# A change to a kernel

A Trainium2 kernel in raw Bass. Each change is traced through the code before it is run; then its result is given, and at the end why.

## The inputs

From the reference program:

~~~python
D_MODEL = 1024
BATCH = 1
SEQ = 256
DEPTH = 1
DEC_BATCH = 8
DEC_SEQ = 1
PAST_LEN = 2048
PAGE_SIZE = 128
HEAD_DIM = 64
D_RWKV = D_MODEL
N_HEADS = D_RWKV // HEAD_DIM
D_DECAY_LORA = 64
D_AAA_LORA = 64
D_GATE_LORA = 128
GN_EPS = 64e-5
D_CONV = D_MODEL
CONV_WIDTH = 31
LN_EPS = 1e-5
N_EXPERTS = 64
N_GROUPS = 8
TOPK_GROUPS = 4
TOP_K = 8
D_EXPERT = 256
D_SHARED = 256
ROUTED_SCALE = 2.5
MOE_BLOCK = 256
RMS_EPS = 1e-6
O_R = 0
O_K = O_R + D_RWKV
O_V = O_K + D_RWKV
O_W = O_V + D_RWKV
O_A = O_W + D_DECAY_LORA
O_G = O_A + D_AAA_LORA
C_RWKV = O_G + D_GATE_LORA
O_GLU = C_RWKV
O_MIX = O_GLU + 2 * D_CONV
C_IN = O_MIX + 2 * D_MODEL
kernel_name = 'rwkv7_conformer_conv_moe_hybrid_step'
~~~

The reference program's inputs, by name, type and shape:

~~~text
x_prompt: float32 [1, 256, 1024]
x_sample: float32 [8, 1, 1024]
state_wkv: float32 [1, 8, 16, 64, 64]
state_shift: float32 [1, 8, 1024]
state_conv: float32 [1, 8, 30, 1024]
norm1_g: float32 [1, 1024]
w_in: float32 [1, 1024, 7424]
mu_shift: float32 [1, 3328]
w0: float32 [1, 1024]
w_decay_up: float32 [1, 64, 1024]
a0: float32 [1, 1024]
a_up: float32 [1, 64, 1024]
g_up: float32 [1, 128, 1024]
k_k: float32 [1, 1024]
k_a: float32 [1, 1024]
r_k: float32 [1, 16, 64]
gn_g: float32 [1, 1024]
gn_b: float32 [1, 1024]
conv_w: float32 [1, 31, 1024]
conv_b: float32 [1, 1024]
cln_g: float32 [1, 1024]
cln_b: float32 [1, 1024]
w_out: float32 [1, 1024, 1024]
norm2_g: float32 [1, 1024]
w_router: float32 [1, 1024, 64]
e_bias: float32 [1, 64]
w_gate: float32 [1, 64, 1024, 256]
w_up: float32 [1, 64, 1024, 256]
w_down: float32 [1, 64, 256, 1024]
ws_gate: float32 [1, 1024, 256]
ws_up: float32 [1, 1024, 256]
ws_down: float32 [1, 256, 1024]
normf_g: float32 [1024]
~~~

## The kernel

This version passes the check below. Parts that the changes do not touch are left out, as marked.

~~~python
import numpy as np
from contextlib import ExitStack
import concourse.bass as bass
from concourse import mybir
F32 = mybir.dt.float32
U32 = mybir.dt.uint32
I32 = mybir.dt.int32
ALU = mybir.AluOpType
ACT = mybir.ActivationFunctionType
AX = mybir.AxisListType
D = 1024
NP = 256
NS = 8
NT = NP + NS
NCOL = NP + 2 * NS
KT = D // 128
NG = 4
CH = 64
# ... lines 19 to 24 stand in the diff
NOROW = 16384
GN_EPS, LN_EPS, RMS_EPS = 64e-5, 1e-5, 1e-6
# ... lines 27 to 78 left out
CONST_ARRAY, CONST_OFF = constants()
NCONST = CONST_ARRAY.shape[1]
def layer_step(nc, A, out, stop=9):
    ctx = ExitStack()
    with ctx:
# ... lines 84 to 87 left out
        class Arena:
            def __init__(self, base, start, end):
                self.base, self.at, self.end = base, start, end
            def take(self, *dims):
                n = int(np.prod(dims))
                ap = self.base[:, self.at:self.at + n]
                self.at += n
                assert self.at <= self.end, (self.at, self.end)
                names = 'abcd'[:len(dims)]
                if len(dims) > 1:
                    ap = ap.rearrange(f"p ({' '.join(names)}) -> p {' '.join(names)}",
                                      **{names[i]: dims[i] for i in range(len(dims))})
                return ap
        TOTAL = 53200
        big = sb("big", [128, TOTAL])
        keep = Arena(big, 0, TOTAL)
        const = keep.take(NCONST)
        K = {k: const[:, a:b] for k, (a, b) in CONST_OFF.items()}
        ident = K['ident']
        xrow0 = keep.at
        xrow = keep.take(3, D)
# ... lines 109 to 113 left out
        stat = keep.take(16)
        front0 = keep.at
        F = Arena(big, front0, TOTAL)
        C = F.take(KT, NCOL)
        GB = F.take(KT, NCOL)
        MA = F.take(KT, NCOL)
# ... lines 120 to 133 left out
        GA = F.take(2, NCOL)
# ... lines 135 to 169 left out
        flat = lambda x: x.rearrange({3: "p a b -> p (a b)", 4: "p a b c -> p (a b c)"}[len(x.shape)])
        junk, shiftrows, convrows = flat(SMT), flat(AR), flat(X1)
        vecrows = flat(X2)[:, 0:128]
        P2 = Arena(big, after_groups0, TOTAL)
        w_out_sb = P2.take(KT, D)
# ... lines 175 to 181 stand in the diff
        ZP, B = ps[0:2], ps[2:8]
        names = """
# ... lines 184 to 191 left out
        S = {n: sem(n) for n in names}
# ... lines 193 to 198 left out
            def note(ins, name):
                cnt[name] = cnt.get(name, 0) + 1
                ins.then_inc(S[name], 1)
            def link(ins, name):
                note(ins, name)
                eng.wait_ge(S[name], cnt[name])
# ... lines 205 to 207 left out
        def wait(eng, name, k):
            if k > 0:
                eng.wait_ge(S[name], k)
# ... lines 211 to 223 left out
        w_in = A['w_in'][0].rearrange("(k p) c -> p k c", p=128)
        halves = ((0, 64), (64, 128))
# ... lines 226 to 235 stand in the diff
        hsh = E.take(2, NT)
        sgs = E.take(2, NT)
        GT = [x[:, j, :] for x in (hsh, sgs) for j in range(2)]
        wr = E.take(KT, NE)
        ebias = E.take(NE)
        sc, rp, MK = (E.take(3, NE) for _ in range(3))
        bibm = E.take(6 * NE)
        bi, bm = (bibm[:, 3 * NE * i:3 * NE * i + 3 * NE].rearrange("p (t e) -> p t e", t=3) for i in range(2))
# ... lines 244 to 250 left out
        posm = E.take(3, NE)
        cntf, cnti = E.take(1), E.take(1).bitcast(I32)
# ... lines 253 to 278 stand in the diff
        hT1 = hT[0].rearrange("p j n -> p (j n)")[:, 0:2 * SLOTS].rearrange("p (j n) -> p j n", j=2)
        for n in """wgu_in wd_in""".split():
            for i in range(NSLOT):
                S[f'{n}{i}'] = sem(f'{n}{i}')
        for i in range(NXE):
# ... lines 284 to 290 stand in the diff
          sc_ready2 grow_in wr_in h2_ready h2std_ready x2_ready x2t_mm x2t_ready rt_mm sc_ready
          mk_ready pos_mm cnt_ready shg_mm shs_ready shh_ready shd_mm shy_ready oh_ready xet_ready h_mm
# ... lines 293 to 295 left out
        def load_item(sp, part, slot, src):
            if part < 2:
                dst, ap = slot_w[slot][0][:, part], src.rearrange("(p k) f -> p k f", k=KT)
            else:
                dst, ap = slot_w[slot][1], src.rearrange("(j p) d -> p j d", p=128)
            sp.dma_start(dst, ap).then_inc(S[('wgu_in', 'wgu_in', 'wd_in')[part] + str(slot)], 16)
        def expert_w(part, e):
            name = ('w_gate', 'w_up', 'w_down')[part]
            if isinstance(e, int):
                return A[name][0, e]
            return A[name][0, bass.ds(e, 1)].rearrange("a r c -> (a r) c")
        def y_stores(b):
# ... lines 308 to 314 stand in the diff
            return ps[(1, 2, 0, 3, 5, 6)[n]] if q == NPAIR - 1 else ps[(1, 2, 0)[n % 3]]
        def moe_sp(sp):
# ... lines 317 to 327 stand in the diff
            sp.dma_start(grow, A['normf_g'].rearrange("(a d) -> a d", a=1).partition_broadcast(128)) \
# ... lines 329 to 347 stand in the diff
                with sp.If(count > SLOTS * c):
                    if c == 1:
                        sp.wait_ge(S['yx_mm'], NPAIR)
                    with sp.Fori(0, NE) as e:
# ... lines 352 to 358 left out
                        for part, name in enumerate(('w_gate', 'w_up', 'w_down')):
# ... lines 360 to 362 left out
                            dst = slot_w[0][0][:, part] if part < 2 else slot_w[0][1]
                            sp.dma_start(dst, ap).then_inc(S['ov_w'], 16)
            for n, t in enumerate(TAIL):
                sp.wait_ge(S['fin_ready'], n + 1)
                dst = out['y_p'][0, 128 * t:128 * t + 128, :] if t < 2 else out['y_s'][:, 0, :]
                sp.dma_start(dst, xrow[0:tile_rows(t), t, :]).then_inc(S['fin_out'], 16)
            sp.wait_ge(S['fin_out'], 48)
        def tile_rows(t):
            return 128 if t < 2 else NS
        def moe_pe(pe, note, mm):
# ... lines 373 to 380 left out
            pe.wait_ge(S['x2t_ready'], 6)
            pe.wait_ge(S['wr_in'], 32)
# ... lines 383 to 419 stand in the diff
                    ins = mm(ps_idx[0:n, col:col + 1], oh[0:r, t, :], K['token'][0:r, t:t + 1], t == 0, t == 2)
                return ins
            def index(q):
                pe.wait_ge(S['oh_ready'], q + 1)
                wait(pe, 'idx_ready', 2 * q)
                note(lists(2 * SLOTS, q % NIX, OH[q % 2]), 'idx_mm')
            def turn(q):
                pe.wait_ge(S[f'gath{q % NXE}'], 16 * (q // NXE + 1))
                if q == NPAIR - 1:
                    pe.wait_ge(S['cb_sum'], 6)
                for h in range(2):
                    wait(pe, 'xet_ready', 2 * q - 1 + h)
# ... lines 432 to 435 left out
            def gate_up(q, k0, k1):
                if k0 == 0:
                    pe.wait_ge(S['xet_ready'], 2 * q + 2)
                    wait(pe, 'hid_ready', q - 1)
                    for e in (2 * q, 2 * q + 1):
                        pe.wait_ge(S[f'wgu_in{e % NSLOT}'], 32 * filled(e))
                bank = ps_gu[q % 2]
# ... lines 443 to 450 left out
            def turn_hidden(q):
                pe.wait_ge(S['hid_ready'], q + 1)
                wait(pe, 'ht_ready', q)
# ... lines 454 to 457 left out
            def down(q):
                pe.wait_ge(S['ht_ready'], q + 1)
                wait(pe, 'ye_act', q)
                wait(pe, 'ye_dve', q)
                for e in (2 * q, 2 * q + 1):
                    pe.wait_ge(S[f'wd_in{e % NSLOT}'], 16 * filled(e))
                for h in range(2):
                    for j in range(2):
                        for x in range(2):
                            lo = SLOTS * x
                            ins = mm(ps_y[h][lo:lo + SLOTS, :], hT[q % 2][:, j, lo:lo + SLOTS],
                                     slot_w[(2 * q + x) % NSLOT][1][:, j, 512 * h:512 * h + 512], j == 0, j == 1)
# ... lines 470 to 475 stand in the diff
                pe.wait_ge(S['idx_ready'], 2 * NPAIR)
                wait(pe, 'g_ready', q - FIRST)
                for t in range(3):
                    r = tile_rows(t)
                    ins = nc.tensor.transpose(ps_idx[:, 128 * t:128 * t + r],
                                              OHg[0:r, t, :, :].rearrange("p x n -> p (x n)"), ident[0:r, 0:r])
                note(ins, 'g_mm')
            def combine(q):
# ... lines 484 to 487 left out
                for n, (t, h) in enumerate(COMB):
                    r = tile_rows(t)
                    i = 6 * (q - FIRST) + n
                    wait(pe, 'cb_sum', 6 * (q - FIRST) if q == NPAIR - 1 else i - 2)
                    note(mm(comb_bank(q, n)[0:r, :], GT[q - FIRST][:, 128 * t:128 * t + r],
                            ye[q % NYE][:, 512 * h:512 * h + 512]), 'cb_mm')
# ... lines 494 to 512 stand in the diff
                    turn(q + 1)
            combine(NPAIR - 2)
            turn_hidden(NPAIR - 1)
            down(NPAIR - 1)
            for c in range(1, MAXPASS):
                with pe.If(count > SLOTS * c):
# ... lines 519 to 547 left out
                    pe.wait_ge(S['ov_act'], 3 * NE * c)
                    pe.wait_ge(S['ov_dve'], 5 * NE * c)
            combine(NPAIR - 1)
# ... lines 551 to 557 stand in the diff
            for t in range(3):
                r = tile_rows(t)
                for h in range(2):
                    act.wait_ge(S['x2t_mm'], 2 * t + h + 1)
                    note(fn(x2T[:, 4 * h:4 * h + 4, 128 * t:128 * t + r],
                            B[2 * t + h][:, :].rearrange("p (k c) -> p k c", k=4)[:, :, 0:r], ACT.Copy), 'x2t_ready')
            act.wait_ge(S['rt_mm'], 1)
# ... lines 565 to 574 stand in the diff
                    if h == 0:
                        wait(act, 'h_mm', q - 1)
                    note(fn(xeT[q % 2][:, 4 * h:4 * h + 4, :].rearrange("p k n -> p (k n)"), ps_x[h][:, :], ACT.Copy),
                         'xet_ready')
            def sigma(q):
                act.wait_ge(S['h_mm'], q + 1)
                wait(act, 'htr_mm', q - 1)
                note(fn(hid[q % 2], ps_gu[q % 2][:, 0:FE], ACT.Sigmoid), 'sig_ready')
            def hidden_turned(q):
                act.wait_ge(S['htr_mm'], q + 1)
                wait(act, 'yx_mm', q - 1)
                note(fn(hT[q % 2].rearrange("p j n -> p (j n)"), ps_ht[:, 0:FE], ACT.Copy), 'ht_ready')
            def store(q):
                act.wait_ge(S['yx_mm'], q + 1)
                if q < FIRST + NYE:
                    wait(act, f'y_out{q % NYE}', 16 * (q // NYE))
                else:
# ... lines 592 to 597 stand in the diff
                if q == NPAIR - 1:
                    store(q - 1)
                sigma(q)
                if q == 4:
                    act.wait_ge(S['cnt_ready'], 1)
# ... lines 603 to 609 left out
            for c in range(1, MAXPASS):
                with act.If(count > SLOTS * c):
                    if c == 1:
                        for b in range(NYE):
                            act.wait_ge(S[f'y_out{b}'], y_stores(b))
                    with act.Fori(0, NE) as e:
# ... lines 616 to 620 left out
                        fn(hid1, ps_gu[0][:, 0:2 * SLOTS], ACT.Sigmoid).then_inc(S['ov_act'], 1)
                        act.wait_ge(S['ov_pe'], 4 * n)
                        fn(ye1[0:SLOTS, 0:512], ps_y[0][0:SLOTS, :], ACT.Copy).then_inc(S['ov_act'], 1)
# ... lines 624 to 628 left out
            for n, t in enumerate(TAIL):
# ... lines 630 to 632 left out
                note(fn(stat[0:r, 3 + t:4 + t], stat[0:r, t:t + 1], ACT.Sqrt, scale=1.0 / D,
                        bias=K['rms_eps'][0:r, :]), 'fin_std')
        def moe_dve(dve, note, link, v):
# ... lines 636 to 651 stand in the diff
                link(v.reciprocal(stat[0:r, 6 + t:7 + t], stat[0:r, 12 + t:13 + t]), chain)
                link(v.scalar_tensor_tensor(
# ... lines 654 to 657 left out
            dve.wait_ge(S['sc_ready2'], 3)
# ... lines 659 to 687 left out
            link(v.reciprocal(den, den), chain)
            link(v.tensor_scalar(den, den, 2.5, None, M), chain)
# ... lines 690 to 699 stand in the diff
                                     K['slot'][:, 0:SLOTS].unsqueeze(1).unsqueeze(1).broadcast_to([128, 3, 2, SLOTS]),
                                     posm[:, :, 2 * q:2 * q + 2].unsqueeze(3).broadcast_to([128, 3, 2, SLOTS]),
                                     ALU.is_equal), 'oh_ready')
            def fetch_rows(q):
                c = slice(q % NIX, q % NIX + 1)
                dve.wait_ge(S['idx_mm'], q + 1)
                if q >= NIX:
                    dve.wait_ge(S[f'gath{(q - NIX) % NXE}'], 16 * ((q - NIX) // NXE + 1))
                    dve.wait_ge(S[f'y_out{q % NYE}'], 16 * ((q - NIX) // NYE + 1))
                note(v.tensor_scalar(idxu[:, c], ps_idx[:, c], float(NOROW), None, AD), 'idx_ready')
# ... lines 710 to 727 stand in the diff
                note(v.tensor_tensor(hid[q % 2], hid[q % 2], ps_gu[q % 2][:, FE:2 * FE], M), 'hid_ready')
            def take(q):
                dve.wait_ge(S['yx_mm'], q + 1)
                if q < FIRST + NYE:
                    wait(dve, f'y_out{q % NYE}', 16 * (q // NYE))
                else:
                    dve.wait_ge(S['cb_mm'], 6 * (q - NYE - FIRST + 1))
                note(v.tensor_copy(ye[q % NYE][:, 512:1024], ps_y[1][:, :]), 'ye_dve')
            def pair(q):
                if q + 3 < NPAIR:
# ... lines 738 to 756 stand in the diff
                                     .broadcast_to([128, 3, 2, SLOTS]),
                                     posm[:, :, 2 * q:2 * q + 2].unsqueeze(3).broadcast_to([128, 3, 2, SLOTS]),
                                     ALU.is_equal), chain)
                note(v.tensor_tensor(OHg, OHg, gate[:, :, 2 * q:2 * q + 2].unsqueeze(3)
                                     .broadcast_to([128, 3, 2, SLOTS]), M), 'og_ready')
# ... lines 762 to 768 stand in the diff
                    dve.wait_ge(S['cb_mm'], i + 1)
                    wait(dve, 'cb_sum', i - 5)
                    x = xrow[0:r, t, 512 * h:512 * h + 512]
                    note(v.tensor_tensor(x, x, comb_bank(q, n)[0:r, :], AD), 'cb_sum')
                    if q == NPAIR - 1 and h == 1:
# ... lines 774 to 792 stand in the diff
            link(v.tensor_tensor(code, code, posm, AD), chain)
# ... lines 794 to 797 left out
            for t in range(3):
                link(v.max(out=code8[:, t, :], in_=code[:, t, :]), chain)
                link(v.tensor_tensor(E8, code[:, t, :].unsqueeze(1).broadcast_to([128, 8, NE]),
                                     code8[:, t, :].unsqueeze(2).broadcast_to([128, 8, NE]), ALU.is_equal), chain)
# ... lines 802 to 813 stand in the diff
                if q == 4:
# ... lines 815 to 817 left out
            for c in range(1, MAXPASS):
                with dve.If(count > SLOTS * c):
                    if c == 1:
                        for b in range(NXE):
                            dve.wait_ge(S[f'gath{b}'], 16 * len(range(b, NPAIR, NXE)))
                        for b in range(NYE):
                            dve.wait_ge(S[f'y_out{b}'], y_stores(b))
# ... lines 825 to 857 left out
        def moe_pool(pool, link, gp):
            def fetch(n, x, col, sem_name):
                pool.indirect_dma_start(out=x[0:n, :], out_offset=None, in_=xg,
# ... lines 861 to 873 stand in the diff
                    pool.wait_ge(S['idx_ready'], 2 * q + 1)
                    wait(pool, 'xtr_mm', 2 * (q - NXE + 1))
                    fetch(2 * SLOTS, xe[q % NXE], q % NIX, f'gath{q % NXE}')
                if i == 4:
                    pool.wait_ge(S['cnt_ready'], 1)
                    count = pool.value_load(cnti[0:1, 0:1])
                if i >= 4 and i - 4 < FIRST:
# ... lines 881 to 885 left out
                    pool.indirect_dma_start(out=yrows[0:PASS, :],
# ... lines 887 to 903 stand in the diff
                        with pool.Fori(0, NE) as e:
# ... lines 905 to 908 left out
            for c in range(1, MAXPASS):
                with pool.If(count > SLOTS * c):
                    with pool.If(count < SLOTS * (c + 1) + 1):
                        pool.wait_ge(S['ov_out'], 16 * NE * c)
                        for t in TAIL:
                            r = tile_rows(t)
                            for j in range(8):
                                pool.indirect_dma_start(
                                    out=back[0:r, t, j, :], out_offset=None, in_=yrows[0:PASS * (c + 1), :],
                                    in_offset=bass.IndirectOffsetOnAxis(ap=rowl[0:r, t, j:j + 1], axis=0),
                                    bounds_check=PASS * (c + 1) - 1, oob_is_err=False) \
                                    .then_inc(S['back_in'], 16)
        @block.sync
        def _(sp):
            sp.dma_start(const, A['const']).then_inc(S['consts_in'], 16)
# ... lines 924 to 973 left out
            for q in range(1 + NSEC * NG):
# ... lines 975 to 978 left out
                if q == 1:
                    sp.dma_start(wlora[0:64, :], A['w_decay_up'][0]).then_inc(S['lora_in'], 16)
                    sp.dma_start(wlora[64:128, :], A['a_up'][0]).then_inc(S['lora_in'], 16)
                    sp.dma_start(wgate, A['g_up'][0]).then_inc(S['lora_in'], 16)
# ... lines 983 to 998 left out
            sp.wait_ge(S['samp_out'], 16 * NS * NG)
            for h in range(2):
# ... lines 1001 to 1009 stand in the diff
            note, link = counted(pe)
            def mm(out_, lhsT, rhs, start=True, stop=True):
                return nc.tensor.matmul(out_, lhsT=lhsT, rhs=rhs, start=start, stop=stop)
# ... lines 1013 to 1049 left out
            def rkv_of_next(g, step):
                if g + 1 < NG:
                    at, end = 3 * step, 3 * step + 3
                    while at < end:
                        k0 = at % KT
# ... lines 1055 to 1065 left out
            for g in range(NG):
# ... lines 1067 to 1108 left out
                def tr_units(src):
                    bank = ring_bank()
# ... lines 1111 to 1113 left out
                def tr_v():
                    bank = ring_bank()
                    for u in range(NU):
                        at = CH * (u % NCH)
                        ins = heads(bank[:, CH * u:CH * u + CH], LZS[g % 2][:, 2, u // NCH, at:at + CH], K['eye_st'])
                    note(ins, 'tr_mm')
                def tr_samples():
                    bank = ring_bank()
# ... lines 1122 to 1125 left out
                def tr_conv_state():
                    pe.wait_ge(scr_in, 16 * (g + 1))
                    bank = ring_bank()
# ... lines 1129 to 1133 left out
                def tr_new_conv():
                    bank = ring_bank()
# ... lines 1136 to 1200 left out
                bank = ring_bank()
# ... lines 1202 to 1205 left out
                bank = ring_bank()
# ... lines 1207 to 1235 left out
                ins = mm(ZP[1][:, 0:NCOL], K['ones'], CS[:, k, :], k == 0, k == KT - 1)
            note(ins, 'cv_mm')
# ... lines 1238 to 1249 stand in the diff
        def _(act):
            note, link = counted(act)
            def fn(out_, in_, f, **kw):
                return nc.scalar.activation(out_, in_, f, **kw)
            act.wait_ge(S['consts_in'], 16)
            act.wait_ge(S['x_in'], 16)
            for t in range(3):
                rows = 128 if t < 2 else NS
# ... lines 1258 to 1297 left out
            for g in range(NG):
# ... lines 1299 to 1318 left out
                def gate_tile(i):
                    act.wait_ge(S['zt_mm'], z0 + i + 1)
                    dst = GA[:, i - 10, :] if i < 12 else GB[:, 2 * g + i - 12, :]
# ... lines 1322 to 1387 left out
        def _(dve):
# ... lines 1389 to 1397 left out
            for t in range(3):
                rows = 128 if t < 2 else NS
# ... lines 1400 to 1420 left out
            for g in range(NG):
# ... lines 1422 to 1491 left out
                bank = lambda i: B[i][:, :].rearrange("p (u n) -> p u n", u=NU)
# ... lines 1493 to 1609 left out
        def _(pool):
# ... lines 1611 to 1664 left out
    A = {n[3:]: nc.dram_tensor(n, a.shape, F32, kind="ExternalInput").ap() for n, a in arrays.items()}
# ... lines 1666 to 1669 left out
~~~

## The check

Each version is built for the chip and then run in the instruction-level simulator with its race detector on. The run must end, and the outputs must be finite and agree with the reference within bounds. A version can fail by a data race, a semaphore race, a deadlock, NaN or inf, wrong values, a read of memory that it has not written, or a refusal by the build. The simulator fills memory that was never written with NaN and refuses most reads of bytes that still belong to an earlier tile. The race detector takes semaphore waits and drains, with what follows from them, as order. Queue order serves between TensorE's matmuls and transposes, except in the row-tile case below; on another engine it does not order a compute instruction's write after an earlier compute instruction's read, whatever the distance. It also counts as data races, when nothing orders them, two engines on one PSUM bank and 32-partition quadrant, reads included; two matmuls from different row tiles of one tiling mode into one bank and quadrant; and two Pool instructions in which different Q7 cores both read or both write the same 16 partitions, the cores being counted from each operand's start partition. A wait on an engine's compute instruction covers its earlier compute instructions. Most reads of SBUF or PSUM bytes last written under another tensor's name are refused, padding included.

## Change 1, to the kernel above

~~~diff
--- before.py
+++ after.py
@@ -19,6 +19,7 @@
 NCH = NP // CH
 NU = 2 * NCH
 CW = 31
+QD = D // 4
 NE, FE = 64, 256
 SLOTS = 64
 MAXPASS = (NT + SLOTS - 1) // SLOTS
@@ -175,7 +176,8 @@
         CD = P2.take(KT, NCOL)
         CS = P2.take(KT, NCOL)
         lnr = P2.take(NCOL)
-        hrow_x = P2.take(3, D)
+        hrow_x = P2.take(2, D)
+        hq_x = P2.take(D // 4)
         qd = [nc.dram_tensor(f"qd{g}", (48, 256), F32).ap() for g in range(NG)]
         od = [nc.dram_tensor(f"od{g}", (128, 16), F32).ap() for g in range(NG)]
         ps = [ctx.enter_context(nc.psum_tensor(f"bank{i}", [128, 512], F32)) for i in range(8)]
@@ -226,10 +228,11 @@
         PASS = NE * SLOTS
         xg = nc.dram_tensor("xg", (NT, D), F32).ap()
         yrows = nc.dram_tensor("yrows", (MAXPASS * PASS, D), F32).ap()
-        NSLOT = 4
+        NSLOT = 5
+        SHARED_SLOT = 3
         NXE, NYE, NIX = 3, 2, 8
         ring0 = TOTAL - NSLOT * 3 * 2048
-        assert P2.at <= ring0, (P2.at, ring0)
+        assert P2.at <= ring0 + 6144, (P2.at, ring0)
         E = Arena(big, front0, ring0)
         x2p = E.take(3, D)
         x2T = E.take(KT, NT)
@@ -253,26 +256,34 @@
         OH = [E.take(3, 2 * SLOTS) for _ in range(2)]
         code, code8, gate8 = E.take(3, NE), E.take(3, 8), E.take(3, 8)
         rowf, rowu = E.take(3, 8), E.take(3, 8).bitcast(U32)
-        gate8e, gate8l, rowl = E.take(3, 8), E.take(3, 8), E.take(3, 8).bitcast(U32)
-        E8 = E.take(8, NE)
+        gate8a, gate8b, gate8l = (E.take(3, 8) for _ in range(3))
+        rowb, rowl = (E.take(3, 8).bitcast(U32) for _ in range(2))
+        E8 = wr
         NPAIR = NE // 2
         NLATE = 4
         FIRST = NPAIR - NLATE
-        early = [x2p[:, i, :] for i in range(3)]
+        HALF = NPAIR // 2
+        TAKE_A, TAKE_B = 3, 8
+        NEB = 3
         xeT = [E.take(KT, 2 * SLOTS) for _ in range(2)]
         hid = [E.take(FE) for _ in range(2)]
         hT = [E.take(2, 2 * SLOTS) for _ in range(2)]
         idxu = E.take(8).bitcast(U32)
         rowsu = E.take(8).bitcast(U32)
         noslot = E.take(8)
-        xe = [E.take(D) for _ in range(NXE)]
+        xe = [x2p[:, i, :] for i in range(NXE)]
         ye = [E.take(D) for _ in range(NYE)]
+        early = [x2T.rearrange("p k n -> p (k n)")[:, D * i:D * i + D] for i in range(2)] + [E.take(D)]
+        shs = ye[1]
         slot_w = []
         for i in range(NSLOT):
-            W_ = Arena(big, ring0 + i * 6144, ring0 + (i + 1) * 6144)
+            at = ring0 + (i + 1) % NSLOT * 6144
+            W_ = Arena(big, at, at + 6144)
             slot_w.append((W_.take(2, KT, FE), W_.take(2, D)))
         back = big[:, ring0:ring0 + 24 * D].rearrange("p (t j d) -> p t j d", t=3, j=8)
         ps_idx, ps_x, ps_gu, ps_ht, ps_y = ps[0], (ps[1], ps[2]), (ps[3], ps[4]), ps[5], (ps[6], ps[7])
+        ps_rt, ps_pos = ps[0], ps[1]
+        ps_sh, ps_sd = (ps[4], ps[5], ps[6], ps[7]), (ps[3], ps[5], ps[6], ps[7], ps[4])
         xe1, ye1, oh1 = xe[0], ye[0], OH[0][:, :, 0:SLOTS]
         xeT1 = xeT[0].rearrange("p k n -> p (k n)")[:, 0:KT * SLOTS].rearrange("p (k n) -> p k n", k=KT)
         hid1 = hid[0][:, 0:2 * SLOTS]
@@ -284,7 +295,7 @@
             S[f'gath{i}'] = sem(f'gath{i}')
         for i in range(NYE):
             S[f'y_out{i}'] = sem(f'y_out{i}')
-        for i in range(3):
+        for i in range(NEB):
             S[f'early_in{i}'] = sem(f'early_in{i}')
         for n in """
           idx_mm idx_ready xtr_mm x2_out ov_gath passed ov_out code_ready sum_ready ov_sum og_ready g_mm g_ready cb_mm cb_sum early_sum back_in ov_pe ov_act ov_dve
@@ -308,7 +319,7 @@
             return 16 * len(range(b, FIRST, NYE))
         TAIL = (0, 2, 1)
         def filled(e):
-            return e // NSLOT + 1 + (e % NSLOT == NSLOT - 1)
+            return e // NSLOT + 1 + (e % NSLOT == SHARED_SLOT)
         COMB = tuple((t, h) for t in TAIL for h in range(2))
         ROW_LIMIT = 2 * SLOTS * FIRST
         def comb_bank(q, n):
@@ -317,11 +328,11 @@
             sp.wait_ge(S['xn_ready'], 3)
             sp.dma_start(grow, A['norm2_g'][0:1, :].partition_broadcast(128)).then_inc(S['grow_in'], 16)
             for part, n in enumerate(('ws_gate', 'ws_up', 'ws_down')):
-                load_item(sp, part, NSLOT - 1, A[n][0])
+                load_item(sp, part, SHARED_SLOT, A[n][0])
             for e in range(3):
                 for part in range(3):
                     load_item(sp, part, e, expert_w(part, e))
-            sp.wait_ge(S['h2_ready'], 6)
+            sp.wait_ge(S['h2_ready'], 8)
             sp.dma_start(wr, A['w_router'][0].rearrange("(p k) e -> p k e", k=KT)).then_inc(S['wr_in'], 16)
             sp.dma_start(ebias, A['e_bias'][0:1, :].partition_broadcast(128)).then_inc(S['wr_in'], 16)
             sp.wait_ge(S['x2_ready'], 3)
@@ -329,19 +340,24 @@
               .then_inc(S['grow_in'], 16)
             sp.dma_start(xg[0:NP, :].rearrange("(t p) d -> p t d", p=128), x2p[:, 0:2, :]).then_inc(S['x2_out'], 16)
             sp.dma_start(xg[NP:NT, :], x2p[0:NS, 2, :]).then_inc(S['x2_out'], 16)
+            for part in range(3):
+                load_item(sp, part, 4, expert_w(part, 4))
             sp.wait_ge(S['shg_mm'], 4)
             load_item(sp, 0, 3, expert_w(0, 3))
             load_item(sp, 1, 3, expert_w(1, 3))
-            sp.wait_ge(S['shy_ready'], 6)
+            sp.wait_ge(S['shd_mm'], 5)
             load_item(sp, 2, 3, expert_w(2, 3))
-            for q in range(2, NPAIR):
-                sp.wait_ge(S['h_mm'], q - 1)
-                for e in (2 * q, 2 * q + 1):
-                    load_item(sp, 0, e % NSLOT, expert_w(0, e))
-                    load_item(sp, 1, e % NSLOT, expert_w(1, e))
-                sp.wait_ge(S['yx_mm'], q - 1)
-                for e in (2 * q, 2 * q + 1):
-                    load_item(sp, 2, e % NSLOT, expert_w(2, e))
+            for q in range(NPAIR):
+                after = [e for e in (2 * q, 2 * q + 1) if e + NSLOT < NE]
+                if after:
+                    sp.wait_ge(S['h_mm'], q + 1)
+                for e in after:
+                    load_item(sp, 0, e % NSLOT, expert_w(0, e + NSLOT))
+                    load_item(sp, 1, e % NSLOT, expert_w(1, e + NSLOT))
+                if after:
+                    sp.wait_ge(S['yx_mm'], q + 1)
+                for e in after:
+                    load_item(sp, 2, e % NSLOT, expert_w(2, e + NSLOT))
             sp.wait_ge(S['cnt_ready'], 1)
             count = sp.value_load(cnti[0:1, 0:1])
             for c in range(1, MAXPASS):
@@ -383,37 +399,43 @@
             for t in range(3):
                 r = tile_rows(t)
                 for k in range(KT):
-                    ins = mm(B[5][0:r, 64 * t:64 * t + 64], x2T[:, k, 128 * t:128 * t + r], wr[:, k, :],
+                    ins = mm(ps_rt[0:r, 64 * t:64 * t + 64], x2T[:, k, 128 * t:128 * t + r], wr[:, k, :],
                              k == 0, k == KT - 1)
             note(ins, 'rt_mm')
-            sw = slot_w[NSLOT - 1]
-            for j in range(2):
-                for part in range(2):
-                    if j == 0 and part == 0:
-                        pe.wait_ge(S[f'wgu_in{NSLOT - 1}'], 32)
-                    for k in range(KT):
-                        ins = mm(ps[2 * part + j][:, 0:NT], sw[0][:, part, k, 128 * j:128 * j + 128], x2T[:, k, :],
-                                 k == 0, k == KT - 1)
-                    note(ins, 'shg_mm')
+            sw = slot_w[SHARED_SLOT]
+            def shared_gate_up(j, part):
+                for k in range(KT):
+                    ins = mm(ps_sh[2 * part + j][:, 0:NT], sw[0][:, part, k, 128 * j:128 * j + 128], x2T[:, k, :],
+                             k == 0, k == KT - 1)
+                note(ins, 'shg_mm')
+            def shared_down(t):
+                if t < 2:
+                    for h in range(2):
+                        for j in range(2):
+                            ins = mm(ps_sd[2 * t + h][:, :], hsh[:, j, 128 * t:128 * t + 128],
+                                     sw[1][:, j, 512 * h:512 * h + 512], j == 0, j == 1)
+                        note(ins, 'shd_mm')
+                    return
+                for j in range(2):
+                    for i in range(4):
+                        ins = mm(ps_sd[4][32 * i:32 * i + NS, 0:QD], hsh[:, j, NP:NT], sw[1][:, j, QD * i:QD * i + QD],
+                                 j == 0, j == 1)
+                note(ins, 'shd_mm')
+            pe.wait_ge(S[f'wgu_in{SHARED_SLOT}'], 32)
+            shared_gate_up(0, 0)
+            shared_gate_up(0, 1)
+            shared_gate_up(1, 0)
             pe.wait_ge(S['mk_ready'], 1)
             for t in range(3):
                 for s in range(t + 1):
-                    ins = mm(ps[7][:, 64 * t:64 * t + 64], K['before'] if s == t else K['ones'], MK[:, s, :],
+                    ins = mm(ps_pos[:, 64 * t:64 * t + 64], K['before'] if s == t else K['ones'], MK[:, s, :],
                              s == 0, s == t)
             for s in range(3):
-                ins = mm(ps[7][:, 192:256], K['ones'], MK[:, s, :], s == 0, s == 2)
+                ins = mm(ps_pos[:, 192:256], K['ones'], MK[:, s, :], s == 0, s == 2)
             note(ins, 'pos_mm')
-            pe.wait_ge(S['shh_ready'], 2)
-            pe.wait_ge(S[f'wd_in{NSLOT - 1}'], 16)
-            for n, (t, h) in enumerate((t, h) for t in range(3) for h in range(2)):
-                r = tile_rows(t)
-                bank = ps[(4, 5, 6, 1, 2, 3)[n]]
-                for j in range(2):
-                    ins = mm(bank[0:r, :], hsh[:, j, 128 * t:128 * t + r], sw[1][:, j, 512 * h:512 * h + 512],
-                             j == 0, j == 1)
-                note(ins, 'shd_mm')
+            shared_gate_up(1, 1)
             pe.wait_ge(S['rout_ready'], 1)
-            pe.wait_ge(S['shy_ready'], 6)
+            pe.wait_ge(S['sc_ready2'], 3)
             def lists(n, col, oh):
                 for t in range(3):
                     r = tile_rows(t)
@@ -470,6 +492,10 @@
                 note(ins, 'yx_mm')
             for q in range(3):
                 index(q)
+            pe.wait_ge(S['shh_ready'], 2)
+            pe.wait_ge(S[f'wd_in{SHARED_SLOT}'], 16)
+            shared_down(0)
+            pe.wait_ge(S['cnt_ready'], 1)
             turn(0)
             def turn_gates(q):
                 pe.wait_ge(S['og_ready'], q - FIRST + 1)
@@ -494,19 +520,27 @@
             for q in range(NPAIR):
                 if q + 3 < NPAIR:
                     index(q + 3)
-                if q in (FIRST + 1, FIRST + 2):
-                    turn_gates(2 * q - FIRST - 2)
-                    turn_gates(2 * q - FIRST - 1)
+                if FIRST <= q < FIRST + 2:
+                    turn_gates(2 * q - FIRST)
                 if q >= FIRST + 2:
                     combine(q - 2)
                 if q == 4:
                     count = pe.value_load(cnti[0:1, 0:1])
+                if q == 0:
+                    pe.wait_ge(S['shy_ready'], 2)
                 gate_up(q, 0, 4)
+                if q == 0:
+                    shared_down(1)
+                    shared_down(2)
                 if q:
                     turn_hidden(q - 1)
+                if FIRST <= q < FIRST + 2:
+                    turn_gates(2 * q - FIRST + 1)
                 if q == NPAIR - 1:
                     down(q - 1)
                 gate_up(q, 4, KT)
+                if q == 0:
+                    pe.wait_ge(S['shy_ready'], 5)
                 if 0 < q < NPAIR - 1:
                     down(q - 1)
                 if q + 1 < NPAIR:
@@ -551,7 +585,7 @@
         def moe_act(act, note, link, fn):
             for t in range(3):
                 r = tile_rows(t)
-                act.wait_ge(S['h2_ready'], 2 * t + 2)
+                act.wait_ge(S['h2_ready'], (2, 4, 8)[t])
                 link(fn(ye[1][0:r, :], xrow[0:r, t, :], ACT.Square, accum_out=stat[0:r, 9 + t:10 + t]), 'act_chain')
                 note(fn(stat[0:r, 12 + t:13 + t], stat[0:r, 9 + t:10 + t], ACT.Sqrt, scale=1.0 / D,
                         bias=K['rms_eps'][0:r, :]), 'h2std_ready')
@@ -565,10 +599,10 @@
             act.wait_ge(S['sc_ready'], 1)
             for t in range(3):
                 r = tile_rows(t)
-                note(fn(sc[0:r, t, :], B[5][0:r, 64 * t:64 * t + 64], ACT.Sigmoid), 'sc_ready2')
+                note(fn(sc[0:r, t, :], ps_rt[0:r, 64 * t:64 * t + 64], ACT.Sigmoid), 'sc_ready2')
             for j in range(2):
                 act.wait_ge(S['shg_mm'], 2 * j + 1)
-                note(fn(sgs[:, j, :], ps[j][:, 0:NT], ACT.Sigmoid), 'shs_ready')
+                note(fn(sgs[:, j, :], ps_sh[j][:, 0:NT], ACT.Sigmoid), 'shs_ready')
             def turned(q):
                 for h in range(2):
                     act.wait_ge(S['xtr_mm'], 2 * q + h + 1)
@@ -592,6 +626,9 @@
                     act.wait_ge(S['cb_mm'], 6 * (q - NYE - FIRST + 1))
                 note(fn(ye[q % NYE][:, 0:512], ps_y[0][:, :], ACT.Copy), 'ye_act')
             turned(0)
+            act.wait_ge(S['shd_mm'], 5)
+            for i in range(4):
+                note(fn(shs[0:NS, QD * i:QD * i + QD], ps_sd[4][32 * i:32 * i + NS, 0:QD], ACT.Copy), 'shs_ready')
             for q in range(NPAIR):
                 if q:
                     hidden_turned(q - 1)
@@ -636,16 +673,19 @@
             M, AD = ALU.mult, ALU.add
             chain = 'dve_chain'
             dve.wait_ge(S['wo_mm'], 1)
-            dve.wait_ge(S['hx_in'], 32)
+            dve.wait_ge(S['hx_in'], 16 * 5)
             dve.wait_ge(S['shift_out'], 48)
-            for t in range(3):
-                r = tile_rows(t)
+            for t in range(2):
                 for h in range(2):
-                    note(v.tensor_tensor(xrow[0:r, t, 512 * h:512 * h + 512], B[2 * t + h][0:r, :],
-                                         hrow_x[0:r, t, 512 * h:512 * h + 512], AD), 'h2_ready')
+                    note(v.tensor_tensor(xrow[:, t, 512 * h:512 * h + 512], B[2 * t + h][:, :],
+                                         hrow_x[:, t, 512 * h:512 * h + 512], AD), 'h2_ready')
+            dve.wait_ge(S['wo_mm'], 2)
+            for i in range(4):
+                at = slice(32 * i, 32 * i + NS)
+                note(v.tensor_tensor(xrow[0:NS, 2, QD * i:QD * i + QD], B[4][at, 0:QD], hq_x[at, :], AD), 'h2_ready')
             note(v.memset(sc, 0.0), 'sc_ready')
             dve.wait_ge(S['grow_in'], 16)
-            dve.wait_ge(S['h2_ready'], 6)
+            dve.wait_ge(S['h2_ready'], 8)
             for t in range(3):
                 r = tile_rows(t)
                 dve.wait_ge(S['h2std_ready'], t + 1)
@@ -690,10 +730,8 @@
             link(v.tensor_tensor(gate, rp, den.unsqueeze(2).broadcast_to([128, 3, NE]), M), chain)
             link(v.tensor_scalar(bm, MK, -1e6, 1e6, M, AD), chain)
             dve.wait_ge(S['pos_mm'], 1)
-            link(v.tensor_tensor(posm, bm, ps[7][:, 0:192].rearrange("p (t e) -> p t e", t=3), AD),
+            link(v.tensor_tensor(posm, bm, ps_pos[:, 0:192].rearrange("p (t e) -> p t e", t=3), AD),
                  'rout_ready')
-            link(v.tensor_reduce(cntf, ps[7][:, 192:256], AX.X, ALU.max), chain)
-            link(v.tensor_copy(cnti, cntf), 'cnt_ready')
             def onehot(q):
                 wait(dve, 'idx_mm', q - 1)
                 note(v.tensor_tensor(OH[q % 2].rearrange("p t (x n) -> p t x n", x=2),
@@ -710,18 +748,20 @@
                 link(v.tensor_scalar(noslot[:, c], ps_idx[:, c], 0.0, float(NOROW), ALU.is_equal, M), chain)
                 note(v.tensor_scalar(rowsu[:, c], noslot[:, c], K['slot_row'], float(2 * SLOTS * q), AD, AD),
                      'idx_ready')
+            def shared_hidden(j):
+                dve.wait_ge(S['shs_ready'], j + 1)
+                link(v.tensor_tensor(sgs[:, j, :], sgs[:, j, :], ps_sh[j][:, 0:NT], M), chain)
+                dve.wait_ge(S['shg_mm'], 2 * j + 2)
+                note(v.tensor_tensor(hsh[:, j, :], sgs[:, j, :], ps_sh[2 + j][:, 0:NT], M), 'shh_ready')
+            def shared_rows(t):
+                for h in range(2):
+                    dve.wait_ge(S['shd_mm'], 2 * t + h + 1)
+                    x = xrow[:, t, 512 * h:512 * h + 512]
+                    note(v.tensor_tensor(x, x, ps_sd[2 * t + h][:, :], AD), 'shy_ready')
             onehot(0)
             onehot(1)
-            for j in range(2):
-                dve.wait_ge(S['shs_ready'], j + 1)
-                link(v.tensor_tensor(sgs[:, j, :], sgs[:, j, :], ps[j][:, 0:NT], M), chain)
-                dve.wait_ge(S['shg_mm'], 2 * j + 2)
-                note(v.tensor_tensor(hsh[:, j, :], sgs[:, j, :], ps[2 + j][:, 0:NT], M), 'shh_ready')
-            for n, (t, h) in enumerate((t, h) for t in range(3) for h in range(2)):
-                r = tile_rows(t)
-                dve.wait_ge(S['shd_mm'], n + 1)
-                x = xrow[0:r, t, 512 * h:512 * h + 512]
-                note(v.tensor_tensor(x, x, ps[(4, 5, 6, 1, 2, 3)[n]][0:r, :], AD), 'shy_ready')
+            link(v.tensor_reduce(cntf, ps_pos[:, 192:256], AX.X, ALU.max), chain)
+            shared_hidden(0)
             def hidden(q):
                 dve.wait_ge(S['sig_ready'], q + 1)
                 link(v.tensor_tensor(hid[q % 2], hid[q % 2], ps_gu[q % 2][:, 0:FE], M), chain)
@@ -738,19 +778,21 @@
                     fetch_rows(q + 3)
                 if q + 4 < NPAIR:
                     onehot(q + 4)
-                if q in (FIRST + 1, FIRST + 2):
-                    late_gates(2 * q - FIRST - 2)
-                    late_gates(2 * q - FIRST - 1)
+                if FIRST <= q < FIRST + 2:
+                    late_gates(2 * q - FIRST)
+                    late_gates(2 * q - FIRST + 1)
                 if q >= FIRST + 2:
                     add_late(q - 2)
                 if q == NPAIR - 1:
-                    add_early(16, 24)
+                    add_early(40, 48)
                     take(q - 1)
                 hidden(q)
                 if 0 < q < NPAIR - 1:
                     take(q - 1)
-                if q in (FIRST + 1, FIRST + 2):
-                    add_early(8 * (q - FIRST - 1), 8 * (q - FIRST))
+                if HALF + 3 <= q < HALF + 11:
+                    add_early(TAKE_A * (q - HALF - 3), TAKE_A * (q - HALF - 2))
+                if FIRST + 1 <= q < FIRST + 3:
+                    add_early(24 + TAKE_B * (q - FIRST - 1), 24 + TAKE_B * (q - FIRST))
             def late_gates(q):
                 wait(dve, 'g_mm', q - FIRST)
                 link(v.tensor_tensor(OHg, K['slot'][:, 0:SLOTS].unsqueeze(1).unsqueeze(1)
@@ -762,7 +804,7 @@
                 dve.wait_ge(S['g_mm'], q - FIRST + 1)
                 note(v.tensor_copy(GT[q - FIRST], ps_idx[:, 0:NT]), 'g_ready')
             def add_late(q):
-                dve.wait_ge(S['early_sum'], 8 * min(q - FIRST + 1, 3))
+                dve.wait_ge(S['early_sum'], min(32 + TAKE_B * (q - FIRST), 48))
                 for n, (t, h) in enumerate(COMB):
                     r = tile_rows(t)
                     i = 6 * (q - FIRST) + n
@@ -774,19 +816,26 @@
                         dve.wait_ge(S['cb_sum'], i + 1)
                         note(v.memset(den[:, 0:1], 0.0), 'sum_ready')
             def add_early(k0, k1):
-                wait(dve, 'cb_sum', 6 * (k0 // 8))
+                wait(dve, 'cb_sum', 6 * ((k0 - 24) // TAKE_B))
                 for k in range(k0, k1):
-                    t, j = TAIL[k // 8], k % 8
+                    t, j = TAIL[k % 24 // 8], k % 8
+                    gate8e = gate8a if k < 24 else gate8b
                     r = tile_rows(t)
-                    dve.wait_ge(S[f'early_in{k % 3}'], 16 * (k // 3 + 1))
+                    dve.wait_ge(S[f'early_in{k % NEB}'], 16 * (k // NEB + 1))
                     wait(dve, 'early_sum', k)
-                    note(v.scalar_tensor_tensor(out=xrow[0:r, t, :], in0=early[k % 3][0:r, :],
+                    note(v.scalar_tensor_tensor(out=xrow[0:r, t, :], in0=early[k % NEB][0:r, :],
                                                 scalar=gate8e[0:r, t, j:j + 1], in1=xrow[0:r, t, :], op0=M, op1=AD),
                          'early_sum')
             for q in range(2):
                 fetch_rows(q)
                 onehot(q + 2)
             fetch_rows(2)
+            link(v.tensor_copy(cnti, cntf), 'cnt_ready')
+            shared_hidden(1)
+            shared_rows(0)
+            shared_rows(1)
+            dve.wait_ge(S['shs_ready'], 6)
+            note(v.tensor_tensor(xrow[0:NS, 2, :], xrow[0:NS, 2, :], shs[0:NS, :], AD), 'shy_ready')
             pair(0)
             for t in range(3):
                 link(v.tensor_scalar(code[:, t, :], K['slot'][:, 0:NE], float(SLOTS), 1.0, M, AD), chain)
@@ -802,12 +851,18 @@
                 link(v.tensor_tensor(E8, E8, gate[:, t, :].unsqueeze(1).broadcast_to([128, 8, NE]), M), chain)
                 link(v.tensor_reduce(gate8[:, t, :], E8, AX.X, AD), chain)
             link(v.tensor_scalar(rowf, code8, -1.0, None, AD), chain)
-            link(v.scalar_tensor_tensor(out=gate8e, in0=rowf, scalar=float(ROW_LIMIT), in1=gate8, op0=ALU.is_lt, op1=M),
+            def beyond(dst, limit):
+                link(v.tensor_scalar(code8, rowf, float(limit), float(4 * MAXPASS * PASS), ALU.is_lt, M), chain)
+                link(v.tensor_tensor(code8, code8, rowf, AD), chain)
+                link(v.tensor_copy(dst, code8), chain)
+            link(v.scalar_tensor_tensor(out=gate8a, in0=rowf, scalar=float(2 * SLOTS * HALF), in1=gate8, op0=ALU.is_lt,
+                                        op1=M), chain)
+            link(v.scalar_tensor_tensor(out=gate8b, in0=rowf, scalar=float(ROW_LIMIT), in1=gate8, op0=ALU.is_lt, op1=M),
                  chain)
+            link(v.tensor_tensor(gate8b, gate8b, gate8a, ALU.subtract), chain)
             link(v.scalar_tensor_tensor(out=gate8l, in0=rowf, scalar=float(PASS), in1=gate8, op0=ALU.is_ge, op1=M), chain)
-            link(v.tensor_scalar(code8, rowf, float(PASS), float(4 * MAXPASS * PASS), ALU.is_lt, M), chain)
-            link(v.tensor_tensor(code8, code8, rowf, AD), chain)
-            link(v.tensor_copy(rowl, code8), chain)
+            beyond(rowb, 2 * SLOTS * HALF)
+            beyond(rowl, PASS)
             link(v.tensor_copy(rowu, rowf), 'code_ready')
             for q in range(1, NPAIR):
                 pair(q)
@@ -861,13 +916,24 @@
                                         in_offset=bass.IndirectOffsetOnAxis(ap=idxu[0:n, col:col + 1], axis=0),
                                         bounds_check=NT - 1, oob_is_err=False) \
                     .then_inc(S[sem_name], 16)
-            pool.wait_ge(S['h2_ready'], 6)
-            for x in xe:
-                link(gp.memset(x, 0.0), 'xe_zero')
+            pool.wait_ge(S['h2_ready'], 8)
             pool.wait_ge(S['x2_out'], 32)
             pool.wait_ge(S['yrows_in'], 16 * NPAIR)
             pool.wait_ge(S['x2t_mm'], 6)
-            link(gp.memset(x2p[:, 2, :], 0.0), 'xe_zero')
+            for x in (xe[2], early[2]):
+                link(gp.memset(x, 0.0), 'xe_zero')
+            def early_rows(k):
+                t, j = TAIL[k % 24 // 8], k % 8
+                r = tile_rows(t)
+                wait(pool, 'early_sum', k - NEB + 1)
+                rows, end = (rowu, 2 * SLOTS * HALF) if k < 24 else (rowb, ROW_LIMIT)
+                pool.indirect_dma_start(out=early[k % NEB][0:r, :], out_offset=None, in_=yrows[0:PASS, :],
+                                        in_offset=bass.IndirectOffsetOnAxis(ap=rows[0:r, t, j:j + 1], axis=0),
+                                        bounds_check=end - 1, oob_is_err=False) \
+                    .then_inc(S[f'early_in{k % NEB}'], 16)
+            def stored(n):
+                for b in range(NYE):
+                    pool.wait_ge(S[f'y_out{b}'], 16 * len(range(b, n, NYE)))
             for i in range(NPAIR + 1):
                 if i < NPAIR:
                     q = i
@@ -887,17 +953,15 @@
                                             out_offset=bass.IndirectOffsetOnAxis(ap=rowsu[:, c:c + 1], axis=0),
                                             in_=ye[q % NYE], in_offset=None, bounds_check=PASS - 1, oob_is_err=False) \
                         .then_inc(S[f'y_out{q % NYE}'], 16)
-            pool.wait_ge(S['code_ready'], 1)
-            for b in range(NYE):
-                pool.wait_ge(S[f'y_out{b}'], y_stores(b))
-            for k in range(24):
-                t, j = TAIL[k // 8], k % 8
-                r = tile_rows(t)
-                wait(pool, 'early_sum', k - 2)
-                pool.indirect_dma_start(out=early[k % 3][0:r, :], out_offset=None, in_=yrows[0:PASS, :],
-                                        in_offset=bass.IndirectOffsetOnAxis(ap=rowu[0:r, t, j:j + 1], axis=0),
-                                        bounds_check=ROW_LIMIT - 1, oob_is_err=False) \
-                    .then_inc(S[f'early_in{k % 3}'], 16)
+                if HALF + 5 <= i < HALF + 13:
+                    if i == HALF + 5:
+                        pool.wait_ge(S['code_ready'], 1)
+                        stored(HALF)
+                    for k in range(TAKE_A * (i - HALF - 5), TAKE_A * (i - HALF - 4)):
+                        early_rows(k)
+            stored(FIRST)
+            for k in range(24, 48):
+                early_rows(k)
             with pool.If(count > SLOTS):
                 for c in range(1, MAXPASS):
                     with pool.If(count > SLOTS * c):
@@ -1001,9 +1065,11 @@
                 sp.dma_start(w_out_sb[:, :, 512 * h:512 * h + 512],
                              A['w_out'][0].rearrange("(k p) c -> p k c", p=128)[:, :, 512 * h:512 * h + 512]) \
                   .then_inc(S['wout_in'], 16)
-            sp.dma_start(hrow_x[:, 0:2, :], A['x_prompt'][0].rearrange("(t p) d -> p t d", p=128)) \
+            sp.dma_start(hrow_x, A['x_prompt'][0].rearrange("(t p) d -> p t d", p=128)) \
               .then_inc(S['hx_in'], 16)
-            sp.dma_start(hrow_x[0:NS, 2, :], A['x_sample'][:, 0, :]).then_inc(S['hx_in'], 16)
+            for i in range(4):
+                sp.dma_start(hq_x[32 * i:32 * i + NS, :], A['x_sample'][:, 0, QD * i:QD * i + QD]) \
+                  .then_inc(S['hx_in'], 16)
             moe_sp(sp)
         @block.tensor
         def _(pe):
@@ -1238,12 +1304,15 @@
             pe.wait_ge(S['wout_in'], 32)
             for k in range(KT):
                 pe.wait_ge(S['merged_ready'], k + 1)
-                for t in range(3):
-                    lhsT = MA[:, k, 128 * t:128 * t + 128] if t < 2 else MA[:, k, NP + 1:NCOL:2]
-                    rows = 128 if t < 2 else NS
+                for t in range(2):
                     for h in range(2):
-                        ins = mm(B[2 * t + h][0:rows, :], lhsT, w_out_sb[:, k, 512 * h:512 * h + 512],
+                        ins = mm(B[2 * t + h][:, :], MA[:, k, 128 * t:128 * t + 128], w_out_sb[:, k, 512 * h:512 * h + 512],
                                  k == 0, k == KT - 1)
+            note(ins, 'wo_mm')
+            for k in range(KT):
+                for i in range(4):
+                    ins = mm(B[4][32 * i:32 * i + NS, 0:QD], MA[:, k, NP + 1:NCOL:2], w_out_sb[:, k, QD * i:QD * i + QD],
+                             k == 0, k == KT - 1)
             note(ins, 'wo_mm')
             moe_pe(pe, note, mm)
         @block.scalar
~~~

### Trace

1. Hunks in order.
 - `QD = 256`. `hrow_x` becomes 2 tiles; `hq_x` is new (256 columns).
 - `NSLOT = 5`, shared slot 3. `ring0` drops by 6144 columns. The assert allows P2 to reach `ring0 + 6144`.
 - `E8 = wr`, `xe` over `x2p`, `early` over `x2T` plus one new buffer, `shs = ye[1]`. Slot order is rotated; banks are renamed for router, pos and shared.
 - SP: h2_ready 8; expert 4 loaded after x2_ready; loads run 5 ahead.
 - PE: shared steps split around pair 0; late gates moved.
 - ACT: h2_ready (2, 4, 8); four sample copies.
 - DVE: sample adds per quadrant; shared and early steps moved; gate8a, gate8b, rowb added.
 - Pool: fewer memsets; 48 early gathers.
 - Projection: `wo_mm` noted twice, samples second, into B[4] by quadrant.

2. Slots. Old ring0 = 53200 - 24576 = 28624; new = 22480. Slot i starts at ring0 + ((i+1)%5)*6144, so slots 0-3 keep 28624 and up. Slot 4 takes 22480..28624, inside P2's old range. Its load follows `sp.wait_ge(S['x2_ready'], 3)`, which lies behind all h2 sums and so behind wo_mm 2. Its placement over `hrow_x` is therefore closed. `filled(3)` = 0+1+1 = 2 matches shared plus expert 3; `filled(8)` = 3 and `filled(4)` = 1.

3. SP loads. q=0 waits h_mm 1 and loads experts 5, 6 into slots 0, 1. q=29 loads only 63 (58+5). Pair 2 needs 4 and 5, available after pair 0. No cycle appears.

4. Samples. `B[4][32*i:32*i+NS, 0:QD]`: start partitions 0, 32, 64, 96 and M = 8. The start flag clears bank × quadrant, as the Trainium skill's PSUM page states, so four interleaved groups stay apart. `MA[:, k, 257:272:2]` gives 8 columns. DVE takes one PSUM and one SBUF input at 32i. hx_in is 1+4 DMAs = 80. h2_ready is 4+4 = 8.

5. PSUM around pair 0. Router in ps[0]; index waits sc_ready2 3. Pos in ps[1]; `turn(0)` follows cnt_ready, after the reduce. shared_down(0) into ps[3], ps[5] follows shh_ready 2. gate_up(0) into ps[3] follows shy_ready 2. ps[6], ps[7] are free after shh_ready 2. ps[4] is written by shared_down(2), read by ACT after shd_mm 5, and gate_up(1) follows shy_ready 5, behind shs_ready 6. The banks are ordered.

6. Possible cycle at pair 0: DVE runs fetch_rows(0..2), then cnt_ready; PE does index 0..2 first, whose oh_ready 3 comes from onehot(2) after fetch_rows(0). ACT's turned(0) waits only xtr_mm; the PE then continues to shd_mm 5. It progresses.

7. Early gathers. Pool i=21 has issued store 17, then waits y_out for 16 pairs. Could a later store fill the count? ACT's store(16) waits y_out0 at 128 first, so only one store per semaphore is open. Rows below 2048 are bounded by `end - 1`, apart from rows of stores 16 and 17. DVE takes k=0..2 at q=19, after take(18); i=22 needs idx_ready 45 from pair(19)'s start and early_sum 1..3. The last A trip is i=28, q=26, k=21..23. B trips: q=29 gives 24..31, q=30 gives 32..39, q=31 gives 40..47. add_late(28) waits 32, then 40, 48, 48, each reachable. Gates split at 2048 and 3584, with rowb lifted by 81920 below 2048; the values add up once each.

8. Initial bytes: x2T has 2112 columns, all written by ACT; early[0..1] use 2048. early[2] and xe[2] are cleared after x2_out and x2t_mm. E8 over `wr` comes long after rt_mm. shs in ye[1] is read before shy_ready 5, which gates store(1).

9. The moved buffers against the projection. Before, one `wo_mm` covered every projection matmul. Now `dve.wait_ge(S['wo_mm'], 1)` covers only t = 0, 1. ACT's first Square writes `ye[1][0:r, :]` after `act.wait_ge(S['h2_ready'], 2)`, so after wo_mm 1 only. Meanwhile the PE still issues 32 sample matmuls reading `MA` and all of `w_out_sb`. Does ye[1] lie on either?

10. Offsets from front0 in columns. E: x2p 3072, x2T 2112, hsh and sgs 1056, wr 512, ebias 64, sc/rp/MK 576, bibm 384, posm 192, cnt 2, OH 768, code group 240, rowf/rowu 48, gates and rows 120, xeT 2048, hid 512, hT 512, small 24: 12242. With u columns in left-out lines 244-250, ye[0] starts at 12242+u and ye[1] spans 13266+u..14290+u. F: C, GB, MA take 2176 each, so MA ends at 6528, and w_out_sb, which coexists with MA, presumably starts at or after it, ending at 14720 or later (8192 columns).

11. ye[1] starts inside w_out_sb if u < 1454 when P2 starts at 6528, and more readily if it starts a little later. The left-out takes hold `gate`, `den` and small routing pieces; several hundred columns is likely. The old ye[1] stood about 3500 columns higher (xe 3072 and E8 512 came before it), over CD/CS, spent by then. The removal pulled it down onto rows k = 6, 7 of w_out_sb, exactly what the sample loop reads last.

12. Is there another order? ACT's only wait for t=0 is h2_ready 2; the two DVE notes depend on wo_mm 1. `dve.wait_ge(S['wo_mm'], 2)` comes later on DVE. Nothing printed orders the Square's write after the sample matmuls' reads.

13. Space: E needs front0 + 15314 + u ≤ 22480. front0 depends on NCONST and lines 109-113, left out, so no total can be formed. `sc` is cleared only after wo_mm 2, which is fine.

14. Weighing: slots, banks, counts and the early schedule close. What stays open is ACT's scratch write into ye[1] against the second projection group, unordered by any printed line and, by the offsets, very probably inside w_out_sb. The exact address rests on left-out takes. The forecast is a data race in SBUF.

Verdict before the run: it fails with a data race (chance of passing: 36 in 100).

### Result

The version failed with a data race.

~~~text
RaceCondition: Single-core race (core 0)
READ(big) without proper synchronization with prior op WRITE(big) which is Activation instruction #226, but this READ is only synchronized with Activation instructions through #225.
Prior Instruction I-6142 : ACT Activation wait:S[h2_ready]>=2 out=[dt.float32@big_set+20183:[[53200, 128], [1, 1024]], dt.float32@big_set+6043:[[53200, 128], [1, 1]]] in=[dt.float32@big_set+1550:[[53200, 128], [1, 1024]], 0, 1, 0] func=ActivationFunctionType.Square  update:S[act_chain]++1
Current Instruction I-3478 :  PE Matmult out=[dt.float32@bank6_set+16384:[[512, 8], [1, 256]]] in=[dt.float32@big_set+20002:[[53200, 128], [1, 256]], dt.float32@big_set+12563:[[53200, 128], [2, 8]]] start_tensor_calc=False stop_tensor_calc=True tile_size=(128, 32) tile_position=(0, 32) 
~~~

## Trying a fix

Steps 9 to 11 found this. ACT's `Square` writes `ye[1]` at big+20183 (I-6142); the PE's k = 7, i = 1 sample matmul (I-3478) reads `w_out_sb` from big+20002, 256 columns. ACT waits only for h2_ready 2; it needs `wo_mm` 2 once.

~~~diff
--- before.py
+++ after.py
@@ -584,4 +584,5 @@
             combine(NPAIR - 1)
         def moe_act(act, note, link, fn):
+            act.wait_ge(S['wo_mm'], 2)
             for t in range(3):
                 r = tile_rows(t)
~~~

The second `wo_mm` covers every projection read before any `Square`. No cycle arises, since the PE's sample matmuls need nothing from `moe_act`. The arithmetic from the message puts front0 at 6050 and the end of E at 22231, below ring0 = 22480, so space holds. The remaining risk is a second fault hidden behind this one, chiefly early gathers reading `yrows` while stores 16 and later run. Chance of passing: 77 in 100.

The patched version passed the check.

The run confirms that `wo_mm` 2 removes the race and that no second fault shows in the simulator; the patched version was not run on a chip. It cures the fault. It gives up the overlap of the prompt rows' `Square` steps with the sample matmuls, which splitting `wo_mm` had opened for ACT. A scratch clear of `w_out_sb` and of all live data would keep that overlap.

## Why change 1 failed

The deciding rule is in the message: a write on one engine and another engine's read of the same bytes need an order between them. The Trainium skill's architecture page says that engines run in parallel and that unsynchronised access to the same memory is a real hazard, so on a chip squares can replace weights and spoil the sample rows (not run).

Before the change, the one `wo_mm` followed every projection matmul. The scratch also lay 3536 columns higher (3072 + 512 - 48), inside `CS`.

The trace in hindsight. The forecast was right. Steps 9 and 12 decided it, with the right pair and the missing order; the place in `w_out_sb` came from steps 10 and 11, as an estimate. Step 11 is false in "rows k = 6, 7": row 6 ends before column 19746 and the write starts at 20183, so row 7 alone is hit, in its columns 437 to 1023. Its "over CD/CS" is also off: the old place, 23719..24742, lies in `CS` alone. Step 2 is false in "inside P2's old range": from 12578 the old takes of 8192 + 2 * 2176 + 272 + 3072 columns end at 28466, so slot 4, which ends at 28624, runs 158 columns past them. That has no part in the fault.

Steps 10 and 11 rested on left-out takes and a guess for u. The message gives `front0` = 6050 and u = 20183 - 6050 - 13266 = 867, under the bound of 1454, and confirms that `w_out_sb` starts where MA ends. It also closes step 13, as the try's forecast reckoned: 6050 + 15314 + 867 = 22231, under 22480. The risk named there, early gathers beside later stores to `yrows`, did not show in the run.

To carry over. When a completion signal is split into two, or a scratch buffer moves, list every access that the first signal releases and compare its address range with what the second group still reads or writes. Where they overlap and at least one of the two is a write, an order is needed.
